# A change to a kernel

A Trainium2 kernel in raw Bass. Each change is traced through the code before it is run; then its result is given, and at the end why.

## The inputs

From the reference program:

~~~python
D_MODEL = 1024
BATCH = 1
SEQ = 512
DEPTH = 2
HEAD_DIM = 64
GROUP_HEADS = 4
GROUP_WIDTH = GROUP_HEADS * HEAD_DIM
N_GROUPS = 4
MIX_WIDTH = N_GROUPS * GROUP_WIDTH
BLOCK = 128
NEG_INF = -1e30
FOX_H = GROUP_HEADS
FOX_BIAS_INIT = 3.0
MLA_H = GROUP_HEADS
MLA_Q_RANK = D_MODEL // 4
MLA_KV_RANK = D_MODEL // 8
MLA_NOPE = HEAD_DIM
MLA_ROPE = HEAD_DIM // 2
MLA_V = HEAD_DIM
ROPE_THETA = 10000.0
SB_H = GROUP_HEADS
SWA_H = GROUP_HEADS
SWA_KV_H = 2
WINDOW = 128
D_FF = ((8 * D_MODEL + 767) // 768) * 256
ALPHA = (2.0 * DEPTH) ** 0.25
BETA = (8.0 * DEPTH) ** -0.25
SPLIT_SIZES = (
    FOX_H * HEAD_DIM, FOX_H * HEAD_DIM, FOX_H * HEAD_DIM, FOX_H,
    MLA_Q_RANK, MLA_KV_RANK, MLA_ROPE,
    SB_H * HEAD_DIM, SB_H * HEAD_DIM, SB_H * HEAD_DIM,
    SWA_H * HEAD_DIM, SWA_KV_H * HEAD_DIM, SWA_KV_H * HEAD_DIM,
)
IN_WIDTH = sum(SPLIT_SIZES)
MIX_WIDTH_2 = D_MODEL
DA_WIDTH = MIX_WIDTH_2 // 2
SC_WIDTH = MIX_WIDTH_2 // 4
DA_HEAD_DIM = 64
Q_BLOCK = 128
def setup_inputs(seed=0):
    out = dict(first_inputs(seed))
    for name, value in second_inputs(seed + 1).items():
        if name != "x":
            out[name + "_2"] = value
    return out
def setup_inputs(seed=0):
    import zlib
    import numpy as np
    out = dict(_drawn_inputs(seed))
    spreads = {}
    factors = {'fox_b_f': 26.392,
     'mla_g_q': 8.0,
     'mla_g_kv': 4.183,
     'swa_sinks': 3.68,
     'mix_g': 2.832,
     'ffn1_norm_2': 4.28,
     'lam_k1_2': 5.857,
     'lam_k2_2': 8.0,
     'subln_gain_2': 20.45,
     'lru_conv_b_2': 13.626,
     'lru_ba_2': 170.939,
     'lru_bx_2': 64.0,
     'ffn2_norm_2': 6.345,
     'final_norm_2': 21.102,
     'mix_norm_2': 3.077,
     'lru_wa_2': 3.109}
    for name, (base, spread) in spreads.items():
        noise = np.random.default_rng([zlib.crc32(name.encode()), seed]).standard_normal(out[name].shape)
        drawn = base * np.exp(spread * noise) if base else spread * noise
        out[name] = __import__('jax').numpy.asarray(drawn.astype(out[name].dtype))
    for name, factor in factors.items():
        out[name] = (out[name] * factor).astype(out[name].dtype)
    return out
~~~

## The kernel

This version passes the check below. Parts that the changes do not touch are left out, as marked.

~~~python
from contextlib import ExitStack, contextmanager
import math
import numpy as np
import concourse.bass as bass
from concourse import mybir
F32 = mybir.dt.float32
F32R = mybir.dt.float32r
ALU = mybir.AluOpType
ACT = mybir.ActivationFunctionType
AX = mybir.AxisListType
P = 128
D = 1024
S = 512
DEPTH = 2
HD = 64
DC = D // P
TT = S // P
FF = 2816
FC = FF // P
# ... lines 20 to 23 left out
SLOTS = 4
UNIT = 8 * P
# ... lines 26 to 33 left out
C2 = dict(ffn1=0, mix=8, ffn2=16, sc_w=24, lru_w=30, lru_b=38, ba=40, bx=42, lam=44, subln=46,
          final=47, lq1=55, lk1=56, lq2=57, lk2=58)
# ... lines 36 to 40 left out
LN_HALVED = dict(ln1=DC - 2, ln2=DC - 1)
LN_SOURCE = dict(ln1=("wo",), ln2=("ffn", "down"))
def ln_parts(tag):
    first = LN_HALVED[tag]
# ... lines 45 to 52 left out
GROUP_ITEMS = 2 * TT
# ... lines 54 to 59 stand in the diff
    item = item_at(n)
# ... lines 61 to 63 left out
def turned_at(i):
    return i * (i + 1) // 2
def group_at(n, behind):
    g, at = divmod(n - GROUP_ITEMS - behind, GROUP_ITEMS)
# ... lines 68 to 71 left out
        lo, hi = max(m * T5W, bank * S), min((m + 1) * T5W, (bank + 1) * S)
# ... lines 73 to 101 left out
        for key in mine:
# ... lines 103 to 106 left out
    def done(self, key, n=1):
        assert key not in self.events, (self.name, key)
        self.total += n
        self.events[key] = [self.total, {}]
        self.open[-1].append(key)
        self.counts.found[self.name] = self.events
        return self.sem, n
    def number(self, key, rounds=None):
# ... lines 115 to 117 left out
        value, loops = known[self.name][key]
# ... lines 119 to 122 left out
    def after(self, key, rounds=None):
        return self.sem, self.number(key, rounds)
# ... lines 125 to 130 left out
        (start, _), (later, loops) = known[self.name][first], known[self.name][again]
        name, _, i = self.counts.loops[-1]
# ... lines 133 to 135 left out
    def slot(self, key, depth):
        if not self.counts.known:
            return 0
        value, loops = self.counts.known[self.name][key]
        assert all(each % depth == 0 for each, _ in loops.values()), (self.name, key, loops)
        return (value - self.credit - 1) % depth
def build(nc, t, known):
    counts = Counts(known)
    loop = counts.loop
    with ExitStack() as ctx:
        def sb(name, shape, dt=F32):
            return ctx.enter_context(nc.sbuf_tensor(name, shape, dt))
        def overlay(*entries):
            with ExitStack() as scope:
                return [scope.enter_context(nc.sbuf_tensor(*entry)) for entry in entries]
        counts.signals = []
        def signal(name, credit=0):
            s = Signal(counts, ctx.enter_context(nc.semaphore(name)), name, credit)
            counts.signals.append(s)
            return s
        resid = sb("resid", [P, DC, S])
# ... lines 157 to 159 left out
        ident = sb("ident", [P, P])
# ... lines 161 to 163 left out
        ones = sb("ones", [P, P])
        zero = sb("zero", [P, 2])
        par1 = sb("par1", [P, N1])
        par2 = sb("par2", [P, N2 + 2])
        small = sb("small", [P, 128])
        cum = sb("cum", [4, S])
        sb("to_line", [P, 8])
        scale_by, diag = overlay(("scale_by", [P, S], F32), ("diag", [P, 4 * TT, P], F32))
        aug_k, aug_q = overlay(("aug_k", [P, S], F32R), ("aug_q", [P, 4, S], F32R))
        ln_shift, ln_sum, ln_squares, ln_square = overlay(
# ... lines 174 to 183 stand in the diff
         lat_hi, lat_lo) = overlay(
# ... lines 185 to 189 left out
        _, probs, probs_t = overlay(("kept_through_attention", [P, 30, S], F32), ("probs", [P, 8, S], F32),
# ... lines 191 to 205 stand in the diff
            ("bucket_r", [P, T5W], F32R), ("t5_row", [P, 8, T5W], F32))
# ... lines 207 to 209 left out
        bank_s = [ctx.enter_context(nc.psum_tensor(f"bank_s{i}", [P, S], F32)) for i in range(4)]
        stat_bank = bank_s[3]
# ... lines 212 to 216 left out
        rel_in = signal("rel_in")
# ... lines 218 to 223 stand in the diff
        hi_split = signal("hi_split")
        w_split = signal("w_split", SLOTS)
        w_used = signal("w_used", SLOTS)
        sums = signal("sums")
        scores_ready = signal("scores_ready")
        turned = signal("turned")
        a_read = signal("a_read", 2)
        s_read = signal("s_read", 4)
        x_hi = signal("x_hi")
        squared = signal("squared")
        rooted = signal("rooted")
# ... lines 235 to 237 left out
        v_read = signal("v_read", 2)
        x_lo = signal("x_lo")
        value = signal("value")
        centered = signal("centered")
        scaled = signal("scaled")
        diag_ready = signal("diag_ready")
# ... lines 244 to 247 left out
        dve_step = signal("dve_step")
# ... lines 249 to 271 left out
                    pool.wait_ge(w_used.sem, w_split.before(("unit", u))[1])
                    pool.tensor_tensor(zero[:, 1:2], zero[:, 0:1], zero[:, 0:1], ALU.add)
                    pool.tensor_copy(w_hi[:, u, :], raw[:, u, :]).then_inc(*hi_split.done(("unit", u)))
# ... lines 275 to 278 left out
        def _(pe):
            def a_bank(key):
                pe.wait_ge(*a_read.before(key))
                return bank_a[a_read.slot(key, 2)]
            def v_bank(key):
                pe.wait_ge(*v_read.before(key))
                return bank_v[v_read.slot(key, 2)]
# ... lines 286 to 288 left out
            def unit(key):
                pe.wait_ge(w_split.sem, w_used.number(key))
                return w_used.slot(key, SLOTS)
            def mm3(out, lhs_hi, lhs_lo, rhs_hi, rhs_lo, first, last):
                pe.matmul(out, lhs_hi, rhs_hi, start=first, stop=False)
                pe.matmul(out, lhs_hi, rhs_lo, start=False, stop=False)
                return pe.matmul(out, lhs_lo, rhs_hi, start=False, stop=last)
            def w_tile(u, k, n=P):
                return w_hi[:, u, k * n:(k + 1) * n], w_lo[:, u, k * n:(k + 1) * n]
# ... lines 298 to 305 left out
            def is_split(tag):
                return lambda c: x_lo.after((tag, c))
# ... lines 308 to 321 left out
            def token_sums(key, source, n=0, bank=stat_bank):
                for tile in range(TT):
                    mm = pe.matmul(bank[:, n + tile:n + tile + 1], source[:, tile * P:(tile + 1) * P],
                                   ones[:, 0:1], start=True, stop=True, skip_group_check=True)
                mm.then_inc(*sums.done(key))
            def spread(tag, groups=1, diagonal=diag):
                for g in range(groups):
                    pe.wait_ge(*diag_ready.after((tag, g)))
                    pe.matmul(bank_s[g][:, :], ones[:, :], diagonal[:, g * TT:(g + 1) * TT, :], start=True, stop=True
                              ).then_inc(*sums.done((tag, "spread", g)))
# ... lines 332 to 334 left out
            def early_sums(tag, ready, source):
                pe.wait_ge(*ready)
                token_sums((tag, "sum"), source, 0, a_bank(tag))
# ... lines 338 to 425 left out
            def turn(key, source, n):
                pe.wait_ge(*probs_ready.after(key))
                b = a_bank(key)
# ... lines 429 to 453 stand in the diff
                values_of = dict(fox=lambda j, h: fox_v[:, j, half(h)], mla=lambda j, h: mla_v[:, j, half(h)],
                                 stick=lambda j, h: sw_v[:, j, half(h)],
                                 swa=lambda j, h: sw_v[:, j, 256 + h // 2 * HD:256 + (h // 2 + 1) * HD])[tag]
                for h in PAIRS[tag][p]:
                    pe.wait_ge(*a_read.after((tag, h, TT - 1)))
# ... lines 459 to 546 left out
            def attention():
                scores = dict(fox=fox_scores, mla=mla_scores, stick=stick_scores, swa=swa_scores)
                for n in range(len(STREAM) + TURN_LAG + 1):
# ... lines 550 to 558 left out
                    if item_at(m):
                        tag, p, i = item_at(m)
                        for k, h in enumerate(PAIRS[tag][p]):
# ... lines 562 to 571 stand in the diff
                    n, cut = (i + 1) * P, slice(i * P, (i + 1) * P)
                    lo = max(i - 1, 0) * P
                    banks = s_banks([("diff", h, i, m) for m in range(2)])
                    for m, b in enumerate(banks):
                        pe.matmul(b[:, 0:n], mix2[half(m), h, cut], da_k[half(m), h, 0:n], start=True, stop=True)
                    for m, b in enumerate(banks):
                        pe.matmul(b[:, lo:n], ident_r[:, :], t5_hi[:, 2 * h + m, 256 - (n - lo):256],
                                  start=False, stop=True, skip_group_check=True)
# ... lines 580 to 589 stand in the diff
            pe.wait_ge(*dve_step.after("rel_lo"))
# ... lines 591 to 644 left out
            with loop(pe, "layer2", DEPTH):
# ... lines 646 to 653 left out
                for n in range(2):
# ... lines 655 to 690 stand in the diff
        @block.scalar
        def _(act):
            def a_bank(key):
                return bank_a[a_read.slot(key, 2)]
            def split_hi(tag, c, source, dest=xn_hi):
                act.activation(dest[:, c, :], source, ACT.Copy).then_inc(*x_hi.done((tag, c)))
            def split_hi_half(tag, c, s, source):
                act.activation(xn_hi[:, c, HALVES[s]], source, ACT.Copy).then_inc(*x_hi.done((tag, c, s)))
            def square(key, source, out):
                act.activation(out, source, ACT.Square).then_inc(*squared.done(key))
            def root(tag, groups):
                act.wait_ge(*dve_step.after((tag, "var")))
                act.activation(small[:, 16:16 + groups * TT], small[:, 0:groups * TT], ACT.Sqrt
                               ).then_inc(*rooted.done(tag))
            def copy_bank(key, ready, out, rows=slice(0, P), n=S, func=ACT.Copy, **kw):
                act.wait_ge(*ready.after(key))
                act.activation(out, a_bank(key)[rows, 0:n], func, **kw).then_inc(*a_read.done(key))
            def apply_norm(tag, groups, per, dest):
                for c in range(groups * per):
                    last = c % per == per - 1
                    act.wait_ge(*(scaled if last else value).after((tag, c)))
                    split_hi(tag, c, work[:, c % 4, :], dest)
# ... lines 713 to 716 left out
            def keep_sums(key, g):
                act.wait_ge(*sums.after((key, "sum")))
                act.activation(small[:, g * TT:(g + 1) * TT], a_bank(key)[:, 0:TT], ACT.Copy).then_inc(*a_read.done(key))
# ... lines 720 to 785 left out
            def exp_item(key, slot, n, item):
                act.wait_ge(*row_max.after(key))
# ... lines 788 to 802 stand in the diff
                tag, p, i = item_at(m)
                lo, n = first_block(tag, i), i + 1 - first_block(tag, i)
# ... lines 805 to 918 left out
            act.wait_ge(*par2_in.after("first"))
            act.wait_ge(*x_lo.after(("ln2", DC - 1, 1)))
            gained("first", C2["ffn1"], lambda c: None)
            with loop(act, "layer2", DEPTH) as l:
# ... lines 923 to 929 stand in the diff
                    copy_bank(("lg", n), w_used, lru_g[:, n, :])
                for n in range(2):
                    copy_bank(("scc", n), w_used, sc_c[:, n, :])
# ... lines 933 to 940 stand in the diff
                act.activation(small[:, 96:98], lam, ACT.Abs).then_inc(*act_step.done("lam_abs"))
                act.wait_ge(*act_step.after("lam_abs"))
# ... lines 943 to 950 stand in the diff
                                  bias=par2[:, C2[column] + c:C2[column] + c + 1])
                act.wait_ge(*a_read.after(("gate", "i", 1)))
                act.wait_ge(*dve_step.after("s8"))
                for c in range(2):
                    act.activation(lru_a[:, c, :], gate_r[:, c, :], ACT.Exp, scale=small[:, 104 + c:105 + c]
                                   ).then_inc(*act_step.done(("lru_a", c)))
                    act.activation(gate_r[:, c, :], gate_r[:, c, :], ACT.Tanh, scale=small[:, 102 + c:103 + c]
                                   ).then_inc(*act_step.done(("tanh", c)))
                for c in range(2):
                    act.wait_ge(*dve_step.after(("mult2", c)))
                    act.activation(gate_r[:, c, :], gate_r[:, c, :], ACT.Sqrt).then_inc(*act_step.done(("mult", c)))
# ... lines 962 to 988 stand in the diff
                ffn_scaled("ffn2", "rms3")
                act.wait_ge(*par2_in.after("next"))
                gained("next", C2["ffn1"], lambda c: act.wait_ge(*v_read.after(("ffn2", "down", c))))
            root("final", 1)
        @block.vector
        def _(dve):
            def v_bank(key):
                return bank_v[v_read.slot(key, 2)]
            def step(ins, key):
                ins.then_inc(*dve_step.done(key))
                dve.wait_ge(*dve_step.after(key))
            def split_lo(tag, c, source, hi=xn_hi, lo=xn_lo):
                dve.wait_ge(*x_hi.after((tag, c)))
                dve.tensor_tensor(lo[:, c, :], source, hi[:, c, :].bitcast(F32), ALU.subtract
                                  ).then_inc(*x_lo.done((tag, c)))
# ... lines 1004 to 1014 left out
            def inverse_root(tag, groups, n, eps, source=stat_bank):
                dve.tensor_scalar(small[:, 0:groups * TT], source[:, 0:groups * TT], 1.0 / n, eps,
                                  ALU.mult, ALU.add).then_inc(*dve_step.done((tag, "var")))
                inverse(tag, groups)
# ... lines 1019 to 1058 left out
            def times_factor(out, signalled, ready, source=None):
                dve.wait_ge(*ready)
                dve.tensor_tensor(out, out if source is None else source, scale_by[:, :], ALU.mult).then_inc(*signalled)
# ... lines 1062 to 1123 left out
                dve.tensor_tensor(work[:, 3, :], resid[:, 0, :], resid[:, 1, :], ALU.add).then_inc(*added.done((tag, "first")))
# ... lines 1125 to 1363 left out
            with loop(dve, "layer2", DEPTH):
# ... lines 1365 to 1376 left out
                for c in range(2):
# ... lines 1378 to 1380 left out
                    for d in (1, 2, 3):
                        ins = dve.scalar_tensor_tensor(out=xr[:, c, d:S], in0=lru_x[:, c, 0:S - d], scalar=w(3 - d),
                                                       in1=xr[:, c, d:S], op0=ALU.mult, op1=ALU.add)
                        step(ins, ("lconv", c, d) if d < 3 else ("xr", c))
                for n in range(2):
                    key = ("scx", n)
                    times_factor(sc_c[:, n, :], dve_step.done(("scc", n)), a_read.after(("scc", n)))
                    times_factor(sc_x[:, n, :], v_read.done(key), w_used.after(key), v_bank(key)[:, :])
# ... lines 1389 to 1404 stand in the diff
                dve.wait_ge(*act_step.after("lam_exp"))
# ... lines 1406 to 1420 left out
                dve.tensor_scalar(small[:, 126:127], small[:, 68:69], par2[:, N2:N2 + 1], None, ALU.subtract
# ... lines 1422 to 1432 stand in the diff
                    step(dve.tensor_scalar(lru_x[:, c, :], gate_r[:, c, :], 1.0, None, ALU.add), ("t1", c))
# ... lines 1434 to 1439 stand in the diff
                    step(dve.tensor_tensor(xr[:, c, :], xr[:, c, :], gate_r[:, c, :], ALU.mult), ("b", c))
# ... lines 1441 to 1443 left out
                    dve.tensor_tensor(mix2[:, 6 + c, :], lru_x[:, c, :], lru_g[:, c, :], ALU.mult
                                      ).then_inc(*dve_step.done(("mix2", 6 + c)))
                for tile in (1, 3):
# ... lines 1447 to 1453 stand in the diff
                            key, k = ("diff", h, i, m), 32 + 2 * (n % 8) + m
# ... lines 1455 to 1457 left out
                    if 1 <= n <= len(heads):
                        h, i = heads[n - 1]
                        w, k, slot = (i + 1) * P, 2 * ((n - 1) % 8), (n - 1) % 4 * 2
                        dve.wait_ge(*s_read.after(("diff", h, i, 1)))
# ... lines 1462 to 1465 left out
                                               None, ALU.mult), ("p0", h, i))
# ... lines 1467 to 1485 stand in the diff
                dve.wait_ge(*par2_in.after("next"))
                down("ffn2", lambda c: gained_lo("next", C2["ffn1"], c))
            factor("final")
            for c in range(DC):
                dve.scalar_tensor_tensor(out=resid[:, c, :], in0=resid[:, c, :], scalar=col(par2, C2, "final", c),
                                         in1=scale_by[:, :], op0=ALU.mult, op1=ALU.mult).then_inc(*scaled.done(("final", c)))
# ... lines 1492 to 1494 left out
def _proj_units(w):
    return [_cols_unit(w[:, c:c + P]) for c in range(0, w.shape[1], P)]
def _row_units(w):
    per = UNIT // w.shape[1]
    return [w[n * per * P:(n + 1) * per * P].reshape(per, P, -1).transpose(1, 0, 2).reshape(P, UNIT)
            for n in range(DC // per)]
# ... lines 1501 to 1508 left out
def _units(a):
# ... lines 1510 to 1516 left out
        first = np.zeros((D, P), np.float32)
# ... lines 1518 to 1536 left out
        out += _proj_units(wo) + _ffn_units(a["w_gate"][l], a["w_up"][l], a["w_down"][l])
# ... lines 1538 to 1546 stand in the diff
    return np.stack(out).reshape(UNITS // SLOTS, SLOTS, P, UNIT)
def _parameters(a):
    pairs = [0, 2, 1, 3]
    par1 = np.zeros((DEPTH, P, N1), np.float32)
    par2 = np.zeros((DEPTH + 1, P, N2 + 2), np.float32)
    lru_w = np.zeros((DEPTH, P, 4, P), np.float32)
# ... lines 1553 to 1582 left out
    par2[DEPTH] = par2[DEPTH - 1]
    return par1, par2, lru_w
def _tables():
    at = np.arange(P)
# ... lines 1587 to 1605 left out
    return dict(ident=np.eye(P, dtype=f32), mask=causal, strict=strict,
                bucket_of=bucket_of, rope=np.ascontiguousarray(rope), alibi=np.ascontiguousarray(alibi))
def arrays(inputs):
    a = {k: np.asarray(v) for k, v in inputs.items()}
    par1, par2, lru_w = _parameters(a)
# ... lines 1611 to 1613 left out
def program(nc, ins):
    t = {name: nc.dram_tensor(f"in_{name}", a.shape, F32, kind="ExternalInput").ap() for name, a in ins.items()}
    t["out"] = nc.dram_tensor("out_0", (P, DC, S), F32, kind="ExternalOutput").ap()
    rows = nc.dram_tensor("t5_rows", (8, P, T5W), F32, kind="Internal")
# ... lines 1618 to 1623 left out
    ins = arrays(inputs)
# ... lines 1625 to 1633 left out
~~~

## The check

Each version is built for the chip and then run in the instruction-level simulator with its race detector on. The run must end, and the outputs must be finite and agree with the reference within bounds. A version can fail by a data race, a semaphore race, a deadlock, NaN or inf, wrong values, a read of memory that it has not written, or a refusal by the build. The simulator fills memory that was never written with NaN and refuses most reads of bytes that still belong to an earlier tile.

## Change 1, to the kernel above

~~~diff
--- before.py
+++ after.py
@@ -54,6 +54,22 @@
 FILLERS = (("sq", 0), ("sq", 1), ("sk", 0), ("sk", 1), ("sv", 0), ("sv", 1), ("sv", 2), ("sv", 3),
            ("wq", 0), ("wq", 1), "wk")
 OUT_CHUNK = dict(fox=0, mla=2, stick=4, swa=6)
+DIFF_ITEMS = [(h, i) for h in range(4) for i in range(TT)]
+DIFF_LAG = 2
+DIFF_FILLERS = ((("k2", 1), 0, 2), (("q2", 2), 2, 4), (("k2", 2), 4, 6), (("q2", 3), 6, 8), (("k2", 3), 8, 10),
+                (("scb", 0), 10, 13), (("scb", 1), 13, 16))
+OPEN_ENDS = 3
+EARLY_CHUNKS = ((6, 7), (4, 5))
+def diff_filler_chunks(n):
+    for key, begin, end in DIFF_FILLERS:
+        if begin <= n < end:
+            at = [DC * k // (end - begin) for k in range(end - begin + 1)]
+            return key, range(at[n - begin], at[n - begin + 1])
+    return None, ()
+def diff_filler_ended(n):
+    return next((key for key, _, end in DIFF_FILLERS if end == n), None)
+def head_ending_at(n):
+    return DIFF_ITEMS[n][0] if 0 <= n < len(DIFF_ITEMS) and DIFF_ITEMS[n][1] == TT - 1 else None
 def item_at(n):
     return STREAM[n] if 0 <= n < len(STREAM) else None
 def pair_ending_at(n):
@@ -174,10 +190,10 @@
             ("ln_shift", [P, S], F32), ("ln_sum", [P, S], F32), ("ln_squares", [P, S], F32),
             ("ln_square", [P, 2, S], F32))
         tails, = overlay(("tails", [P, 4, S], F32))
+        _, t5_lo = overlay(("factor_kept", [P, S], F32), ("t5_lo", [P, 8, 256], F32R))
         sb("place_of_factors", [P, 5 * S])
         work = sb("work", [P, 4, S])
         xn_hi, xn_lo = overlay(("xn_hi", [P, DC, S], F32R), ("xn_lo", [P, DC, S], F32R))
-        probs2_t, probs2 = overlay(("probs2_t", [P, 2, TT, S], F32), ("probs2", [P, 8, S], F32))
         sb("place_of_xn", [P, 2 * DC * S])
         h_hi, h_lo = overlay(("h_hi", [P, FC, S], F32R), ("h_lo", [P, FC, S], F32R))
         (qmix, fox_k, fox_v, sb_k, sw_v, swa_k, mla_q, mla_k, mla_v, alibi, cq, rope,
@@ -191,15 +207,20 @@
                                     ("probs_t", [P, 2, turned_at(TT), P], F32))
         lat_diag = qmix[:, 4:6, :].rearrange("p c (t k) -> p (c t) k", k=P)
         group_squares = fox_k
-        (mix2, da_k, da_v, sc_c, sc_x, sc_b, lru_x, lru_g, xr, gate_r, gate_i, lru_a, lru_w, t5_hi, t5_lo) = overlay(
-            ("mix2", [P, DC, S], F32), ("da_k", [P, 4, S], F32), ("da_v", [P, TT, S], F32),
-            ("sc_c", [P, 2, S], F32), ("sc_x", [P, 2, S], F32), ("sc_b", [P, 2, S], F32),
-            ("lru_x", [P, 2, S], F32), ("lru_g", [P, 2, S], F32), ("xr", [P, 2, S], F32),
-            ("gate_r", [P, 2, S], F32), ("gate_i", [P, 2, S], F32), ("lru_a", [P, 2, S], F32),
-            ("lru_w", [P, 4, P], F32), ("t5_hi", [P, 8, 256], F32R),
-            ("t5_lo", [P, 8, 256], F32R))
-        _, mix_hi, mix_lo = overlay(("mix2_again", [P, DC, S], F32), ("mix_hi", [P, DC, S], F32R),
-                                    ("mix_lo", [P, DC, S], F32R))
+        mix2, mix_hi, mix_lo_place, probs2, probs2_t, t5_hi, gate_i = overlay(
+            ("mix2", [P, DC, S], F32), ("mix_hi", [P, DC, S], F32R), ("mix_lo", [P, DC, S], F32R),
+            ("probs2", [P, 8, S], F32), ("probs2_t", [P, 2, turned_at(TT), P], F32), ("t5_hi", [P, 8, 256], F32R),
+            ("gate_i", [P, 2, S], F32))
+        _, da_k, mix_hi_late, da_v, _, sc_c, _, lru_x, lru_g, xr, gate_r, _, _, mix_lo_heads = overlay(
+            ("mix2_again", [P, DC, S], F32), ("da_k", [P, 4, S], F32), ("mix_hi_late", [P, 4, S], F32),
+            ("da_v", [P, TT, S], F32), ("mix_lo_late", [P, 4, S], F32), ("sc_c", [P, 2, S], F32),
+            ("room", [P, 2, S], F32), ("lru_x", [P, 2, S], F32), ("lru_g", [P, 2, S], F32), ("xr", [P, 2, S], F32),
+            ("gate_r", [P, 2, S], F32), ("gap", [P, S], F32), ("t5_hi_again", [P, 8, 256], F32),
+            ("mix_lo_heads", [P, 3, S], F32R))
+        sc_x = mix_hi_late[:, 0:2, :]
+        lru_a, lru_w = work[:, 0:2, :], work[:, 2, :].rearrange("p (m k) -> p m k", k=P)
+        def mix_lo_of(c):
+            return mix_lo_heads[:, c, :] if c < 3 else mix_lo_place[:, c, :]
         bucket_of, rel, rel_far, rel_rows, rel_hi, rel_lo, bucket_r, t5_row = overlay(
             ("bucket_of", [P, T5W], F32), ("rel", [P, 8], F32), ("rel_far", [P, 8], F32),
             ("rel_rows", [P, 8, P], F32), ("rel_hi", [P, 8, P], F32R), ("rel_lo", [P, 8, P], F32R),
@@ -218,6 +239,7 @@
         x_in = [signal(f"x_in{c}") for c in range(DC)]
         par_in = signal("par_in")
         par2_in = signal("par2_in")
+        lru_in = signal("lru_in")
         t5_out = signal("t5_out")
         out_done = signal("out_done")
         fills = signal("fills")
@@ -429,25 +451,7 @@
                 for j in range(n):
                     mm = pe.transpose(b[:, j * P:(j + 1) * P], source[:, j * P:(j + 1) * P], ident[:, :])
                 mm.then_inc(*turned.done(key))
-            def attend(items, scores, turn_item, finish, extra=None):
-                lag = 3
-                for n in range(len(items) + lag + 1):
-                    if n < len(items):
-                        scores(items[n])
-                    if lag <= n < len(items) + lag:
-                        turn_item(n - lag)
-                    if n > lag and items[n - lag - 1][1] == TT - 1:
-                        finish(items[n - lag - 1][0])
-                    if extra:
-                        extra(n)
-            heads = [(h, i) for h in range(4) for i in range(TT)]
-            def values(tag, h, v, pt):
-                pe.wait_ge(*a_read.after((tag, h, TT - 1)))
-                b = v_bank((tag, "out", h))
-                for j in range(TT):
-                    mm = pe.matmul(b[:, j * P:S], v(j, h), pt[:, h % 2, j, j * P:S],
-                                   start=(j == 0), stop=True, skip_group_check=True)
-                mm.then_inc(*sums.done((tag, "out", h)))
+            heads = DIFF_ITEMS
             def half(n):
                 return slice(n * HD, (n + 1) * HD)
             def pair_values(tag, p):
@@ -562,10 +566,6 @@
                             turn((tag, h, i), probs[:, (2 * m + k) % 8, :], i + 1 - first_block(tag, i))
                     if group_at(n, 5):
                         early_sums(group_at(n, 5), added.after((group_at(n, 5), "squares")), group_squares[:, 0, :])
-            def head_sums(n):
-                h = n // 4 - 2
-                if n % 4 == 1 and h in (0, 1):
-                    early_sums(("subln", h), squared.after(("subln", h)), work[:, h, :])
             def diff():
                 def scores(item):
                     h, i = item
@@ -580,10 +580,84 @@
                         pe.matmul(b[:, lo:n], ident_r[:, :], t5_lo[:, 2 * h + m, 256 - (n - lo):256],
                                   start=False, stop=True, skip_group_check=True
                                   ).then_inc(*scores_ready.done(("diff", h, i, m)))
-                attend(heads, scores,
-                       lambda n: turn(("diff", *heads[n]), probs2[:, n % 4 * 2, :], heads[n][1] + 1),
-                       lambda h: values("diff", h, lambda j, h: da_v[:, j, h * P:(h + 1) * P], probs2_t),
-                       lambda n: head_sums(n))
+                def head_values(h):
+                    pe.wait_ge(*a_read.after(("diff", h, TT - 1)))
+                    b = v_bank(("diff", "out", h))
+                    for i in range(TT):
+                        for j in range(i + 1):
+                            mm = pe.matmul(b[:, i * P:(i + 1) * P], da_v[:, j, h * P:(h + 1) * P],
+                                           probs2_t[:, h % 2, turned_at(i) + j, :], start=(j == 0), stop=(j == i),
+                                           skip_group_check=True)
+                    mm.then_inc(*sums.done(("diff", "out", h)))
+                def filler(n):
+                    key, chunks = diff_filler_chunks(n)
+                    if key is None:
+                        return
+                    if 0 in chunks:
+                        filler_bank[key] = v_bank(key)
+                    u = unit(key) if 0 in chunks else w_used.slot(key, SLOTS)
+                    for c in chunks:
+                        mm = mm3(filler_bank[key][:, :], *w_tile(u, c), xn_hi[:, c, :], xn_lo[:, c, :], c == 0, c == DC - 1)
+                    if DC - 1 in chunks:
+                        mm.then_inc(*w_used.done(key))
+                banks = {}
+                def end_chunks(c, ks):
+                    u = w_used.slot(("wout", c), SLOTS)
+                    for k in ks:
+                        if c == 0:
+                            pe.wait_ge(*x_lo.after(("subln", k)))
+                        mm = mm3(banks[c][:, :], *w_tile(u, k), mix_hi[:, k, :], mix_lo_of(k), k == EARLY_CHUNKS[0][0], k == 3)
+                    return mm
+                def open_end(c):
+                    unit(("wout", c))
+                    banks[c] = stat_bank if c == 2 else v_bank(("wout", c))
+                def head_row(h):
+                    pe.wait_ge(*diag_ready.after(("headrow", h)))
+                    if h == 3:
+                        pe.wait_ge(*value.after(("subln", 0)))
+                    pe.matmul(bank_s[h % 3][:, :], ones[:, :], diag[:, h * TT:(h + 1) * TT, :], start=True, stop=True
+                              ).then_inc(*sums.done(("headrow", h)))
+                ready = {0: a_read.after(("v2", 2)), 1: v_read.after(("k2", 1)), 2: v_read.after(("k2", 2)),
+                         3: v_read.after(("k2", 3))}
+                for n in range(len(heads) + DIFF_LAG + 1):
+                    if n < len(heads):
+                        h, i = heads[n]
+                        if i == 0:
+                            pe.wait_ge(*ready[h])
+                        scores(heads[n])
+                    if head_ending_at(n - DIFF_LAG - 1) is not None:
+                        head_values(head_ending_at(n - DIFF_LAG - 1))
+                    filler(n)
+                    if DIFF_LAG <= n < len(heads) + DIFF_LAG:
+                        m = n - DIFF_LAG
+                        turn(("diff", *heads[m]), probs2[:, m % 4 * 2, :], heads[m][1] + 1)
+                    h = n // 4 - 2
+                    if n % 4 == 0 and h >= 0:
+                        early_sums(("subln", h), squared.after(("subln", h)), work[:, h, :])
+                    if n == len(heads):
+                        open_end(0)
+                    if n in (len(heads), len(heads) + 1):
+                        end_chunks(0, EARLY_CHUNKS[n - len(heads)])
+                for h in range(3):
+                    if h == 0:
+                        pe.wait_ge(*s_read.after(("diff", 3, TT - 1, 1)))
+                    head_row(h)
+                open_end(1)
+                end_chunks(1, EARLY_CHUNKS[0] + EARLY_CHUNKS[1])
+                early_sums(("subln", 3), squared.after(("subln", 3)), work[:, 3, :])
+                end_chunks(0, range(3))
+                end_chunks(1, range(3))
+                head_row(3)
+                open_end(2)
+                end_chunks(2, EARLY_CHUNKS[0] + EARLY_CHUNKS[1] + (0, 1, 2))
+                for c in range(OPEN_ENDS):
+                    end_chunks(c, (3,)).then_inc(*w_used.done(("wout", c)))
+                for c in range(OPEN_ENDS, DC):
+                    u = unit(("wout", c))
+                    b = v_bank(("wout", c))
+                    for k in range(DC):
+                        mm = mm3(b[:, :], *w_tile(u, k), mix_hi[:, k, :], mix_lo_of(k), k == 0, k == DC - 1)
+                    mm.then_inc(*w_used.done(("wout", c)))
             pe.sem_inc(w_used.sem, SLOTS)
             pe.wait_ge(*fills.after("ones"))
             pe.wait_ge(*rel_in.after("bucket_of"))
@@ -655,36 +729,28 @@
                     project(("scc", n), a_bank)
                 for n in range(2):
                     project(("scx", n), v_bank)
-                for n in range(2):
-                    project(("scb", n), a_bank)
                 pe.wait_ge(*dve_step.after("lam_products"))
                 pe.matmul(stat_bank[:, 0:2], ones[0:HD, :], small[0:HD, 64:66], start=True, stop=True
                           ).then_inc(*sums.done("lam_sums"))
-                for n in range(4):
-                    project(("q2", n), a_bank)
-                pe.wait_ge(*par_in.after("tables2"))
-                for n in range(4):
-                    if n % 2 == 0:
-                        c = n // 2
-                        pe.wait_ge(*dve_step.after(("xr", c)))
-                        for m, name in enumerate("ri"):
-                            b = a_bank(("gate", name, c))
-                            pe.matmul(b[:, :], lru_w[:, 2 * m + c, :], xr[:, c, :], start=True, stop=True
-                                      ).then_inc(*sums.done(("gate", name, c)))
-                    project(("k2", n), v_bank)
+                for c in range(2):
+                    pe.wait_ge(*lru_in.after("lru_w"))
+                    pe.wait_ge(*dve_step.after(("xr", c)))
+                    for m, name in enumerate("ri"):
+                        b = a_bank(("gate", name, c))
+                        pe.matmul(b[:, :], lru_w[:, 2 * m + c, :], xr[:, c, :], start=True, stop=True
+                                  ).then_inc(*sums.done(("gate", name, c)))
+                project(("q2", 0), v_bank)
+                project(("k2", 0), v_bank)
                 project_rows("v2", 4, S)
                 for n in range(2):
                     unit(("pad", n))
                     pe.matmul(stat_bank[:, 2:4], ones[:, :], ones[:, 0:2], start=True, stop=True
                               ).then_inc(*w_used.done(("pad", n)))
-                pe.wait_ge(*dve_step.after(("q2", 3)))
+                project(("q2", 1), v_bank)
+                pe.wait_ge(*v_read.after(("k2", 0)))
+                pe.wait_ge(*v_read.after(("v2", 3)))
+                pe.wait_ge(*dve_step.after("t5_lo"))
                 diff()
-                for h in (2, 3):
-                    pe.wait_ge(*squared.after(("subln", h)))
-                    token_sums((("subln", h), "sum"), work[:, h, :], h * TT)
-                spread("subln", 4)
-                for c in range(DC):
-                    project(("wout", c), v_bank, is_split("subln") if c == 0 else None, mix_hi, mix_lo)
                 ffn("ffn2", is_split("rms3"), ("rms3", None))
             square_sums("final", added.after(("next", DC - 1)))
             spread("final")
@@ -788,15 +854,14 @@
                 b = bank_s[s_read.slot(key, 4)]
                 act.activation(slot[:, 0:n], b[:, 0:n], ACT.Exp, bias=small[:, 32 + item:33 + item],
                                accum_out=small[:, 64 + item:65 + item]).then_inc(*s_read.done(key))
-            def keep_turned(tag, n, pt, blocks):
-                h, i = heads[n]
-                key = (tag, h, i)
+            def keep_turned(n):
+                h, i = DIFF_ITEMS[n]
+                key = ("diff", h, i)
                 if i == 0 and h >= 2:
-                    act.wait_ge(*sums.after((tag, "out", h - 2)))
+                    act.wait_ge(*sums.after(("diff", "out", h - 2)))
                 act.wait_ge(*turned.after(key))
-                lo = i + 1 - blocks
-                act.activation(pt[:, h % 2, lo:i + 1, i * P:(i + 1) * P],
-                               a_bank(key)[:, 0:blocks * P].rearrange("p (j q) -> p j q", q=P), ACT.Copy
+                act.activation(probs2_t[:, h % 2, turned_at(i):turned_at(i) + i + 1, :],
+                               a_bank(key)[:, 0:(i + 1) * P].rearrange("p (j q) -> p j q", q=P), ACT.Copy
                                ).then_inc(*a_read.done(key))
             heads = [(h, i) for h in range(4) for i in range(TT)]
             def keep_pair(m):
@@ -923,7 +988,7 @@
                 ffn_scaled("ffn1", "rms1")
                 gained("rms2", C2["mix"], lambda c: act.wait_ge(*v_read.after(("ffn1", "down", c))))
                 root("rms2", 1)
-                act.dma_start(lru_w[:, :, :], t["lru_w"][l]).then_inc(*par_in.done("lru_w", 16))
+                act.dma_start(lru_w[:, :, :], t["lru_w"][l]).then_inc(*lru_in.done("lru_w", 16))
                 t5 = da_v[:, :, :].rearrange("p t c -> p (t c)").rearrange("p (m k) -> p m k", k=256)
                 act.dma_start(t5, t["t5_skewed"]).then_inc(*par_in.done("tables2", 16))
                 for n in range(2):
@@ -933,8 +998,6 @@
                 for n in range(2):
                     act.wait_ge(*value.after(("lg", n)))
                     act.activation(lru_g[:, n, :], lru_g[:, n, :], ACT.Gelu_apprx_tanh).then_inc(*act_step.done(("gelu", n)))
-                for n in range(2):
-                    copy_bank(("scb", n), w_used, sc_b[:, n, :])
                 act.wait_ge(*par_in.after("tables2"))
                 act.activation(t5_hi[:, :, :], t5, ACT.Copy).then_inc(*act_step.done("t5_hi"))
                 lam = par2[:, C2["lam"]:C2["lam"] + 2]
@@ -943,8 +1006,6 @@
                 act.activation(small[:, 98:100], small[:, 96:98], ACT.Exp, scale=-1.0).then_inc(*act_step.done("lam_exp"))
                 act.wait_ge(*sums.after("lam_sums"))
                 act.activation(small[:, 66:68], stat_bank[:, 0:2], ACT.Exp).then_inc(*act_step.done("lam_sums"))
-                for n in range(4):
-                    copy_bank(("q2", n), w_used, mix2[:, n, :])
                 for c in range(2):
                     for name, dest, column in (("r", gate_r, "ba"), ("i", gate_i, "bx")):
                         copy_bank(("gate", name, c), sums, dest[:, c, :], func=ACT.Sigmoid,
@@ -962,27 +1023,44 @@
                 act.wait_ge(*dve_step.after("t5_lo"))
                 for tile in (0, 2):
                     copy_bank(("v2", tile), sums, da_v[:, tile, :], scale=small[:, tile:tile + 1])
-                for n in range(len(heads) + 3):
+                def subln_square(h):
+                    act.wait_ge(*v_read.after(("diff", "out", h)))
+                    square(("subln", h), mix2[:, h, :], work[:, h, :])
+                def head_root(first, n):
+                    cols = slice(first * TT, (first + n) * TT)
+                    act.wait_ge(*dve_step.after(("headvar", first)))
+                    act.activation(small[:, 16 + cols.start:16 + cols.stop], small[:, cols], ACT.Sqrt
+                                   ).then_inc(*rooted.done(("head", first)))
+                def head_hi(h):
+                    act.wait_ge(*value.after(("subln", h)))
+                    split_hi("subln", h, work[:, h, :], mix_hi)
+                for n in range(len(heads) + DIFF_LAG):
                     if n < len(heads):
                         h, i = heads[n]
                         for m in range(2):
                             exp_item(("diff", h, i, m), probs2[:, n % 4 * 2 + m, :], (i + 1) * P, 2 * (n % 8) + m)
-                    if n >= 3:
-                        keep_turned("diff", n - 3, probs2_t, heads[n - 3][1] + 1)
+                    if n >= DIFF_LAG:
+                        keep_turned(n - DIFF_LAG)
+                    if n in (2, 3):
+                        act.wait_ge(*dve_step.after(("mix2", n + 4)))
+                        split_hi("subln", n + 4, mix2[:, n + 4, :], mix_hi)
+                    if n in (14, 17):
+                        c = {14: 4, 17: 5}[n]
+                        act.wait_ge(*v_read.after(("scb", c - 4)))
+                        split_hi("subln", c, mix2[:, c, :], mix_hi)
+                    if head_ending_at(n - DIFF_LAG - 2) is not None:
+                        subln_square(head_ending_at(n - DIFF_LAG - 2))
                     h = n // 4 - 2
-                    if h in (0, 1) and n % 4 == 0:
-                        act.wait_ge(*v_read.after(("diff", "out", h)))
-                        square(("subln", h), mix2[:, h, :], work[:, h, :])
-                    if h in (0, 1) and n % 4 == 1:
+                    if n % 4 == 0 and h >= 0:
                         keep_sums(("subln", h), h)
-                for h in (2, 3):
-                    act.wait_ge(*v_read.after(("diff", "out", h)))
-                    square(("subln", h), mix2[:, h, :], work[:, h, :])
-                root("subln", 4)
-                apply_norm("subln", 4, 1, mix_hi)
-                for c in range(4, DC):
-                    act.wait_ge(*dve_step.after(("mix2", c)))
-                    split_hi("subln", c, mix2[:, c, :], mix_hi)
+                    if n == len(heads):
+                        head_root(0, 3)
+                subln_square(3)
+                for h in range(3):
+                    head_hi(h)
+                keep_sums(("subln", 3), 3)
+                head_root(3, 1)
+                head_hi(3)
                 gained("rms3", C2["ffn2"], lambda c: act.wait_ge(*v_read.after(("wout", c))))
                 act.wait_ge(*x_lo.after(("rms3", DC - 1)))
                 act.dma_start(par2[:, :], t["par2"][l + 1]).then_inc(*par2_in.done("next", 16))
@@ -1389,16 +1467,6 @@
                     dve.wait_ge(*dve_step.after(("scc", n)))
                     dve.wait_ge(*v_read.after(key))
                     step(dve.tensor_tensor(sc_x[:, n, :], sc_c[:, n, :], sc_x[:, n, :], ALU.mult), ("sc", n))
-                for c in range(2):
-                    w = lambda k: par2[:, C2["sc_w"] + 2 * k + c:C2["sc_w"] + 2 * k + c + 1]
-                    step(dve.tensor_scalar(sc_c[:, c, :], sc_x[:, c, :], w(2), None, ALU.mult), ("conv", c, 0))
-                    for d in (1, 2):
-                        step(dve.scalar_tensor_tensor(out=sc_c[:, c, d:S], in0=sc_x[:, c, 0:S - d], scalar=w(2 - d),
-                                                      in1=sc_c[:, c, d:S], op0=ALU.mult, op1=ALU.add), ("conv", c, d))
-                    times_factor(sc_b[:, c, :], dve_step.done(("scb", c)), a_read.after(("scb", c)))
-                    dve.wait_ge(*dve_step.after(("scb", c)))
-                    dve.tensor_tensor(mix2[:, 4 + c, :], sc_c[:, c, :], sc_b[:, c, :], ALU.mult
-                                      ).then_inc(*dve_step.done(("mix2", 4 + c)))
                 dve.wait_ge(*act_step.after("t5_hi"))
                 t5 = da_v[:, :, :].rearrange("p t c -> p (t c)").rearrange("p (m k) -> p m k", k=256)
                 dve.tensor_tensor(t5_lo[:, :, :], t5, t5_hi[:, :, :].bitcast(F32), ALU.subtract).then_inc(*dve_step.done("t5_lo"))
@@ -1422,11 +1490,11 @@
                                   ).then_inc(*dve_step.done("neg_lam"))
                 step(dve.tensor_scalar(small[:, 127:128], col(par2, C2, "subln"), par2[:, N2 + 1:N2 + 2], None, ALU.mult),
                      "subln")
-                for n in range(4):
-                    dve.wait_ge(*a_read.after(("q2", n)))
-                    dve.scalar_tensor_tensor(out=mix2[:, n, :], in0=mix2[:, n, :], scalar=HD ** -0.5, in1=scale_by[:, :],
-                                             op0=ALU.mult, op1=ALU.mult).then_inc(*dve_step.done(("q2", n)))
-                for n in range(4):
+                def keep_q(n):
+                    dve.wait_ge(*w_used.after(("q2", n)))
+                    dve.scalar_tensor_tensor(out=mix2[:, n, :], in0=v_bank(("q2", n))[:, :], scalar=HD ** -0.5,
+                                             in1=scale_by[:, :], op0=ALU.mult, op1=ALU.mult).then_inc(*v_read.done(("q2", n)))
+                def keep_k(n):
                     times_factor(da_k[:, n, :], v_read.done(("k2", n)), w_used.after(("k2", n)), v_bank(("k2", n))[:, :])
                 for c in range(2):
                     dve.wait_ge(*act_step.after(("tanh", c)))
@@ -1434,6 +1502,8 @@
                     step(dve.reciprocal(lru_x[:, c, :], lru_x[:, c, :]), ("t2", c))
                     step(dve.scalar_tensor_tensor(out=gate_r[:, c, :], in0=gate_r[:, c, :], scalar=2.0,
                                                   in1=lru_x[:, c, :], op0=ALU.mult, op1=ALU.mult), ("mult2", c))
+                keep_q(0)
+                keep_k(0)
                 for c in range(2):
                     step(dve.tensor_tensor(xr[:, c, :], xr[:, c, :], gate_i[:, c, :], ALU.mult), ("ix", c))
                     dve.wait_ge(*act_step.after(("mult", c)))
@@ -1447,7 +1517,52 @@
                     dve.wait_ge(*(sums.after(("v2", 1)) if tile == 1 else w_used.after(("v2", "unit", 3))))
                     dve.tensor_scalar(da_v[:, tile, :], v_bank(("v2", tile))[:, :], small[:, tile:tile + 1], None, ALU.mult
                                       ).then_inc(*v_read.done(("v2", tile)))
-                for n in range(len(heads) + 5):
+                def short_conv(c):
+                    w = lambda k: par2[:, C2["sc_w"] + 2 * k + c:C2["sc_w"] + 2 * k + c + 1]
+                    step(dve.tensor_scalar(mix2[:, 4 + c, :], sc_x[:, c, :], w(2), None, ALU.mult), ("conv", c, 0))
+                    for d in (1, 2):
+                        step(dve.scalar_tensor_tensor(out=mix2[:, 4 + c, d:S], in0=sc_x[:, c, 0:S - d], scalar=w(2 - d),
+                                                      in1=mix2[:, 4 + c, d:S], op0=ALU.mult, op1=ALU.add), ("conv", c, d))
+                    step(dve.tensor_tensor(mix2[:, 4 + c, :], mix2[:, 4 + c, :], scale_by[:, :], ALU.mult), ("conv", c))
+                def keep_diff_filler(key):
+                    name, n = key
+                    if name == "q2":
+                        keep_q(n)
+                    elif name == "k2":
+                        keep_k(n)
+                    else:
+                        dve.wait_ge(*w_used.after(key))
+                        dve.tensor_tensor(mix2[:, 4 + n, :], v_bank(key)[:, :], mix2[:, 4 + n, :], ALU.mult
+                                          ).then_inc(*v_read.done(key))
+                def late_lo(c):
+                    dve.wait_ge(*x_hi.after(("subln", c)))
+                    dve.tensor_tensor(mix_lo_of(c), mix2[:, c, :], mix_hi[:, c, :].bitcast(F32), ALU.subtract
+                                      ).then_inc(*x_lo.done(("subln", c)))
+                def head_variance(first, n):
+                    cols = slice(first * TT, (first + n) * TT)
+                    dve.wait_ge(*a_read.after(("subln", first + n - 1)))
+                    dve.tensor_scalar(small[:, cols], small[:, cols], 1.0 / P, 1e-5, ALU.mult, ALU.add
+                                      ).then_inc(*dve_step.done(("headvar", first)))
+                def head_diagonals(first, n):
+                    cols = slice(first * TT, (first + n) * TT)
+                    dve.wait_ge(*rooted.after(("head", first)))
+                    step(dve.reciprocal(small[:, cols], small[:, 16 + cols.start:16 + cols.stop]), ("headrstd", first))
+                    for h in range(first, first + n):
+                        for j in range(h * TT, (h + 1) * TT):
+                            ins = dve.tensor_scalar(diag[:, j, :], ident[:, :], small[:, j:j + 1], None, ALU.mult)
+                        ins.then_inc(*diag_ready.done(("headrow", h)))
+                def head_apply(h):
+                    dve.wait_ge(*sums.after(("headrow", h)))
+                    dve.scalar_tensor_tensor(out=work[:, h, :], in0=mix2[:, h, :], scalar=small[:, 127:128],
+                                             in1=bank_s[h % 3][:, :], op0=ALU.mult, op1=ALU.mult).then_inc(*value.done(("subln", h)))
+                def head_lo(h):
+                    dve.wait_ge(*x_hi.after(("subln", h)))
+                    dve.tensor_tensor(mix_lo_of(h), work[:, h, :], mix_hi[:, h, :].bitcast(F32), ALU.subtract
+                                      ).then_inc(*x_lo.done(("subln", h)))
+                keep_q(1)
+                for n in range(len(heads) + DIFF_LAG + 2):
+                    if diff_filler_ended(n):
+                        keep_diff_filler(diff_filler_ended(n))
                     if n < len(heads):
                         h, i = heads[n]
                         for m in range(2):
@@ -1467,19 +1582,32 @@
                         dve.scalar_tensor_tensor(out=probs2[:, slot, 0:w], in0=probs2[:, slot + 1, 0:w],
                                                  scalar=small[:, 97 + k:98 + k], in1=probs2[:, slot, 0:w],
                                                  op0=ALU.mult, op1=ALU.add).then_inc(*probs_ready.done(("diff", h, i)))
-                    if n >= 5 and heads[n - 5][1] == TT - 1:
-                        h = heads[n - 5][0]
+                    h = head_ending_at(n - DIFF_LAG - 2)
+                    if h is not None:
                         keep(("diff", "out", h), sums, mix2[:, h, :])
-                dve.wait_ge(*a_read.after(("subln", 1)))
-                dve.wait_ge(*sums.after((("subln", 3), "sum")))
-                step(dve.tensor_copy(small[:, 2 * TT:4 * TT], stat_bank[:, 2 * TT:4 * TT]), ("subln", "sums"))
-                inverse_root("subln", 4, P, 1e-5, small)
-                apply_norm("subln", 4, 1, lambda c: mix2[:, c, :], lambda c: small[:, 127:128], mix_hi, mix_lo)
-                for c in range(4, DC):
-                    split_lo("subln", c, mix2[:, c, :], mix_hi, mix_lo)
+                    if n in (3, 5):
+                        short_conv((n - 3) // 2)
+                    if n in (4, 6):
+                        late_lo(6 + (n - 4) // 2)
+                    if n == 15:
+                        late_lo(4)
+                    if n == len(heads):
+                        head_variance(0, 3)
+                    if n == len(heads) + 1:
+                        head_diagonals(0, 3)
+                        late_lo(5)
+                for h in range(3):
+                    head_apply(h)
+                for h in range(3):
+                    head_lo(h)
+                head_variance(3, 1)
+                head_diagonals(3, 1)
+                head_apply(3)
+                head_lo(3)
                 for c in range(DC):
                     dve.wait_ge(*w_used.after(("wout", c)))
-                    dve.tensor_tensor(resid[:, c, :], resid[:, c, :], v_bank(("wout", c))[:, :], ALU.add
+                    b = stat_bank if c == 2 else v_bank(("wout", c))
+                    dve.tensor_tensor(resid[:, c, :], resid[:, c, :], b[:, :], ALU.add
                                       ).then_inc(*v_read.done(("wout", c)))
                     gained_lo("rms3", C2["ffn2"], c)
                 ffn_scaled("ffn2", "rms3")
@@ -1538,9 +1666,11 @@
     for l in range(DEPTH):
         q, k, v, b, c, x, lx, lg = np.split(a["w_in_2"][l], [512, 1024, 1536, 1792, 2048, 2304, 2560], axis=1)
         out += _ffn_units(a["ffn1_gate_2"][l], a["ffn1_up_2"][l], a["ffn1_down_2"][l])
-        for w in (lg, lx, c, x, b, q, k):
+        for w in (lg, lx, c, x):
             out += _proj_units(w)
-        out += _row_units(v) + [np.zeros((P, UNIT), np.float32)] * 2
+        q, k = _proj_units(q), _proj_units(k)
+        out += [q[0], k[0]] + _row_units(v) + [np.zeros((P, UNIT), np.float32)] * 2
+        out += [q[1], k[1], q[2], k[2], q[3], k[3]] + _proj_units(b)
         out += _proj_units(a["w_out_2"][l])
         out += _ffn_units(a["ffn2_gate_2"][l], a["ffn2_up_2"][l], a["ffn2_down_2"][l])
     assert len(out) == UNITS
~~~

### Trace

1. Hunks in order:
   - Schedule tables and helpers: 16 items, lag 2, seven fillers.
   - `t5_lo` moves over the factor area, and `probs2`, `probs2_t` leave the xn area.
   - The second-layer overlays are redone; `lru_a`, `lru_w` live in `work`, and `sc_x` in `mix_hi_late`.
   - New semaphore `lru_in`.
   - PE: `attend` is removed; `diff` gains fillers, head rows, and open `wout` groups with `stat_bank` for c=2. q2 and scb move from a banks to v banks, and the gates come before q2.
   - ACT: new turned copies, splits at n=2,3,14,17, and per-head roots.
   - DVE: late conv, fillers and per-head norms.
   - Host: the unit order changes.

2. Do the overlays line up? In fp32 elements:
   - First overlay: mix2 0–4096, mix_hi –8192, mix_lo –12288, probs2 –16384, probs2_t (2·10·128) –18944, t5_hi –20992, gate_i –22016.
   - Second overlay: da_k 4096–6144, mix_hi_late –8192, da_v –10240, mix_lo_late –12288, sc_c –13312, room –14336, lru_x –15360, lru_g –16384, xr –17408, gate_r –18432, gap –18944, t5 again –20992, mix_lo_heads –22528.
   - The end equals h_hi+h_lo, 2·22·512 = 22528. `factor_kept`+`t5_lo` is 512+2048 = 5·S exactly.

3. Does an aliased buffer die too late?
   - da_k (mix_hi 0–3): `head_hi` waits `value`, which follows `headrow`, issued after every score matmul. TensorE matmuls complete in order.
   - sc_x is mix_hi[4:6]. Its last reader, `short_conv(1)`, runs at n=5, and ACT writes chunk 4 at n=14 behind `scb` reads of DVE n=13. Chunks 6 and 7, at n=2 and 3, are elsewhere.
   - da_v tile 3 is mix_lo 3: `head_lo(3)` comes after the head 3 output. mix_lo 0–2 cover gate_i, last read by DVE itself.
   - sc_c, lru_x, lru_g lie in probs2; ACT waits `row_max`, issued by DVE after those reads. xr and gate_r lie in probs2_t, written only after `turned`, later still.

4. `t5_lo` lies over `diag`. Head diagonals are written at DVE n=17, after DVE n=16 waited `s_read` for item 15, so all bias matmuls are over. The earlier row factor is already in `scale_by`, outside t5_lo. `short_conv` still finds it.

5. `lru_w` in `work[:, 2]`: the DMA is issued after `root("rms2")`, whose activation waits the DVE variance, which needs all square sums. PE waits `lru_in`. The next writer of chunk 2, the square of head 2, comes after the gates were copied. `lru_a` in chunks 0–1 is rewritten only after output 0 is kept.

6. Do v-bank claims and releases agree? PE claims k2 1 (n=0), q2 2 (2), k2 2 (4), out0 and q2 3 (6), k2 3 (8), out1 and scb0 (10), scb1 (13), out2 (14), wout0 (16), out3 (18). DVE releases at 2, 4, 6, 7, 8, 10, 11, scb0 13, out2 15, scb1 16, out3 19. The claim order of scb1 and out2 is thus opposite to the release order. With out1=x: scb0 x+1, out2 x+2, scb1 x+3, out3 x+4, wout0 x+5. Slots follow the release numbers: scb1 takes scb0's slot and waits x+1; out2 takes out1's and waits x. Both waits name the right previous tenant, so the swap is harmless. wout0 waits scb1; wout1 (x+6) waits out3. wout2 spends x+7 without using a v bank; wout3 waits wout1, and wout4 waits x+7 on wout0's slot, read by then. The count per layer grows by 6 on v_read and changes by −4 on a_read, so parity holds.

7. Can the engines lock?
   - ACT n=7 squares head 0 after DVE's end of n=7, which needs out0 of PE n=6, scores 7 and exps 6; all come earlier.
   - PE n=8 `early_sums` then needs that square, and turn(6) precedes it, matching ACT's keep_turned, keep_sums order. n=12 and 16 repeat this.
   - n=17 is tight: PE `end_chunks(0, (4,5))` waits x_lo 5, DVE waits x_hi 5, and ACT splits it after `keep_turned(15)`. PE issues turn(15) before `end_chunks`, and probs_ready 15 comes at DVE n=16, so no cycle forms. scb1 is released at the start of DVE n=16.
   - PE n=18 head 3 values need ACT n=17's turned copy; DVE n=19 keeps the output.
   - Tail: rows 0–2 have diagonals from n=17; ACT squares head 3, splits 0–2, then keeps sums 3, while PE issues sums 3 before chunks 0–2. Row 3 then follows.

8. PSUM: `head_row` h=0 waits the last s_read, and rows use bank_s 0–2; row 3 reuses bank_s[0] after `value` of head 0. wout2 in bank_s[3] meets no live score. The pads write `stat_bank` after v2, whose tile 0 a-bank needs gates copied after ACT read `lam_sums`. In `head_values`, `start=(j==0)` clears bits of the bank, yet earlier column blocks are finished, so the PSUM page's rule does no harm. Open wout0 and out3 occupy different banks.

9. Small columns: sums fill 0–15, roots 16–31, row maxima from 32. v2's scales in 0–3 were consumed before `keep_sums(0)` at n=8. Head variance 0–2 waits a_read of head 2. Layouts agree too: turned blocks are stored at `turned_at(i)`+j and read there.

10. Weights: the host emits lg, lx, c, x, q0, k0, v, pads, q1, k1, q2, k2, q3, k3, b0, b1, wout; PE consumes the same. Each filler's chunks cover 0–7: three steps give 0–2, 2–5, 5–8. Three open wout units fit four slots. xn stays intact through n=15 since probs moved off it; rms3 rewrites it after wout. `ready[1..3]` imply the q chunk too, because each q2 release precedes its k2 release.

11. Operands: each DVE instruction has at most one PSUM input, F32R outputs stay F32R, and no GpSimd operand touches PSUM. `filler_bank` is defined in left-out lines, if anywhere; the existing FILLERS suggest it.

12. Forecast: no fault emerges. The riskiest access is the swapped scb1/out2 pair in the v banks, closed by numbering slots from the DVE release order through `v_read.before(key)`. The n=17 chain is closed by the turn standing ahead of `end_chunks`. The version should pass, with residual risk in unseen helper lines.

Verdict before the run: it passes the check (chance of passing: 83 in 100).

### Result

The version passed the check. It also gave the right result on a Trainium2 chip.

## Why change 1 passed

A near version read memory that it had not written, or went out of bounds:

~~~text
RuntimeError: Attempt to read data for sbuf tensor sc_x (id: 69) accessed memory that's potentially conflicting with
  - probs2 (line 166, 
~~~

From that version to this one:

~~~diff
--- before.py
+++ after.py
@@ -212,10 +212,11 @@
             ("probs2", [P, 8, S], F32), ("probs2_t", [P, 2, turned_at(TT), P], F32), ("t5_hi", [P, 8, 256], F32R),
             ("gate_i", [P, 2, S], F32))
-        _, da_k, _, da_v, _, sc_c, sc_x, lru_x, lru_g, xr, gate_r, _, _, mix_lo_heads = overlay(
+        _, da_k, mix_hi_late, da_v, _, sc_c, _, lru_x, lru_g, xr, gate_r, _, _, mix_lo_heads = overlay(
             ("mix2_again", [P, DC, S], F32), ("da_k", [P, 4, S], F32), ("mix_hi_late", [P, 4, S], F32),
             ("da_v", [P, TT, S], F32), ("mix_lo_late", [P, 4, S], F32), ("sc_c", [P, 2, S], F32),
-            ("sc_x", [P, 2, S], F32), ("lru_x", [P, 2, S], F32), ("lru_g", [P, 2, S], F32), ("xr", [P, 2, S], F32),
+            ("room", [P, 2, S], F32), ("lru_x", [P, 2, S], F32), ("lru_g", [P, 2, S], F32), ("xr", [P, 2, S], F32),
             ("gate_r", [P, 2, S], F32), ("gap", [P, S], F32), ("t5_hi_again", [P, 8, 256], F32),
             ("mix_lo_heads", [P, 3, S], F32R))
+        sc_x = mix_hi_late[:, 0:2, :]
         lru_a, lru_w = work[:, 0:2, :], work[:, 2, :].rearrange("p (m k) -> p m k", k=P)
         def mix_lo_of(c):
@@ -1519,9 +1520,9 @@
                 def short_conv(c):
                     w = lambda k: par2[:, C2["sc_w"] + 2 * k + c:C2["sc_w"] + 2 * k + c + 1]
-                    step(dve.tensor_scalar(sc_c[:, c, :], sc_x[:, c, :], w(2), None, ALU.mult), ("conv", c, 0))
+                    step(dve.tensor_scalar(mix2[:, 4 + c, :], sc_x[:, c, :], w(2), None, ALU.mult), ("conv", c, 0))
                     for d in (1, 2):
-                        step(dve.scalar_tensor_tensor(out=sc_c[:, c, d:S], in0=sc_x[:, c, 0:S - d], scalar=w(2 - d),
-                                                      in1=sc_c[:, c, d:S], op0=ALU.mult, op1=ALU.add), ("conv", c, d))
-                    step(dve.tensor_tensor(mix2[:, 4 + c, :], sc_c[:, c, :], scale_by[:, :], ALU.mult), ("conv", c))
+                        step(dve.scalar_tensor_tensor(out=mix2[:, 4 + c, d:S], in0=sc_x[:, c, 0:S - d], scalar=w(2 - d),
+                                                      in1=mix2[:, 4 + c, d:S], op0=ALU.mult, op1=ALU.add), ("conv", c, d))
+                    step(dve.tensor_tensor(mix2[:, 4 + c, :], mix2[:, 4 + c, :], scale_by[:, :], ALU.mult), ("conv", c))
                 def keep_diff_filler(key):
                     name, n = key
~~~

The easiest break is the late `short_conv`, which now runs at n = 3 and 5 inside the attention loop. `probs2` covers elements 12288 to 16384 of the overlay. In the near version `sc_x` sat at 13312 to 14336, which is slots 2 and 3 of `probs2`. Item 1 writes those slots through `probs2[:, n % 4 * 2 + m, :]`, and DVE waits for item 1's `s_read` at n = 2, so at n = 3 columns 0 to 255 of the operand, the width of item 1, were already overwritten. The message names the pair, `sc_x` and `probs2`; that the first refused read is `short_conv(0)`'s is likely.

Here `sc_x = mix_hi_late[:, 0:2, :]` lies at 6144 to 7168, chunks 4 and 5 of `mix_hi`. ACT splits chunks 6 and 7 at n = 2 and 3, elsewhere. It splits chunk 4 at n = 14 behind `v_read.after(("scb", c - 4))`, which DVE signals at n = 13, after `short_conv(1)` at n = 5; chunk 5 follows at n = 17.

The scratch `sc_c`, slots 0 and 1, was likewise written inside `probs2` while the loop was using that buffer; accumulating in `mix2[:, 4 + c, :]` removes that. The rule comes from the code's placement and the message: the data of a buffer read late must not be overwritten through another buffer earlier in the loop.

The trace in hindsight. The forecast was right. Step 3 decided it: it placed `sc_x` in `mix_hi[4:6]`, dated its last read to n=5 and put ACT's write at n=14 behind DVE n=13. It also showed that `sc_c`, `lru_x` and `lru_g` under `probs2` are dead before the exponentials. The final step ranked the v-bank swap as riskiest, while the near run shows the danger in the `sc_x` placement, which step 3 had closed. Left-out lines carried part of step 5 (other users of `work`), step 6 (`before`) and step 11, where `filler_bank` was a guess; the passing result settles that name and the absence of a deadlock in this run.

To carry over. When a computation is moved later into a loop, list each operand's and scratch buffer's byte range in every overlay, and compare its last access with the first loop trip that writes those bytes.
